# A change to a kernel

A Trainium2 kernel in Tile for eight cores. Each change is traced through the code before it is run; then its result is given, and at the end why.

## The inputs

From the reference program:

~~~python
D_MODEL = 2048
BATCH = 1
SEQ = 256
DEPTH = 1
MIX_WIDTH = D_MODEL
FOURIER_WIDTH = MIX_WIDTH // 2
N_FOURIER_GROUPS = 4
FOURIER_GROUP_DIM = FOURIER_WIDTH // N_FOURIER_GROUPS
ATTN_WIDTH = MIX_WIDTH - FOURIER_WIDTH
HEAD_DIM = 128
N_HEADS = ATTN_WIDTH // HEAD_DIM
WINDOW_DILATIONS = ((128, 1), (512, 4), (2048, 16))
D_FF = 4 * D_MODEL
IN_WIDTH = FOURIER_WIDTH + 3 * ATTN_WIDTH
RMS_EPS = 1e-6
kernel_name = "hybrid_fourier_dilated_alibi_block"
_drawn_inputs = setup_float32
def setup_float32(seed: int = 0) -> dict:
    key = jax.random.key(0)
    ks = jax.random.split(key, 10)
    f32 = jnp.float32
    x = jax.random.normal(ks[0], (BATCH, SEQ, D_MODEL), f32)
    norm_mix_g = 1.0 + 0.02 * jax.random.normal(ks[1], (DEPTH, D_MODEL), f32)
    w_in = jax.random.normal(ks[2], (DEPTH, D_MODEL, IN_WIDTH), f32) * D_MODEL ** -0.5
    w_fourier = jax.random.normal(ks[3], (DEPTH, N_FOURIER_GROUPS, FOURIER_GROUP_DIM, FOURIER_GROUP_DIM), f32) * FOURIER_GROUP_DIM ** -0.5
    w_out = jax.random.normal(ks[4], (DEPTH, MIX_WIDTH, D_MODEL), f32) * MIX_WIDTH ** -0.5
    norm_mlp_g = 1.0 + 0.02 * jax.random.normal(ks[5], (DEPTH, D_MODEL), f32)
    w_up = jax.random.normal(ks[6], (DEPTH, D_MODEL, D_FF), f32) * D_MODEL ** -0.5
    w_down = jax.random.normal(ks[7], (DEPTH, D_FF, D_MODEL), f32) * D_FF ** -0.5
    norm_final_g = 1.0 + 0.02 * jax.random.normal(ks[8], (D_MODEL,), f32)
    return {"x": x, "norm_mix_g": norm_mix_g, "w_in": w_in, "w_fourier": w_fourier,
            "w_out": w_out, "norm_mlp_g": norm_mlp_g, "w_up": w_up, "w_down": w_down,
            "norm_final_g": norm_final_g}
def setup_float32(seed=0):
    import zlib
    import numpy as np
    out = dict(_drawn_inputs(seed))
    spreads = {}
    factors = {'norm_mix_g': 4.899, 'norm_mlp_g': 3.251, 'norm_final_g': 2.863}
    for name, (base, spread) in spreads.items():
        noise = np.random.default_rng([zlib.crc32(name.encode()), seed]).standard_normal(out[name].shape)
        drawn = base * np.exp(spread * noise) if base else spread * noise
        out[name] = __import__('jax').numpy.asarray(drawn.astype(out[name].dtype))
    for name, factor in factors.items():
        out[name] = (out[name] * factor).astype(out[name].dtype)
    return out
def setup_inputs():
    return {k: jnp.asarray(v).astype(jnp.bfloat16) for k, v in setup_float32(0).items()}
~~~

## The kernel

This version passes the check below.

~~~python
import math
import ml_dtypes
import numpy as np
import concourse.bass as bass
from concourse import mybir
from concourse.libnrt import logical_to_physical_core_id, PhysicalAddress
from concourse.replica_groups import get_dma_mask_from_physical
F32 = mybir.dt.float32
BF16 = mybir.dt.bfloat16
ALU = mybir.AluOpType
ACTF = mybir.ActivationFunctionType
AX = mybir.AxisListType
ENG = mybir.EngineType
EPS = 1e-6
SEQ = 256
ACT_SET = 6
GROUPS = [list(range(8))]
def input_shard_spec():
    c8 = ("core_a", "core_b", "hbm")
    cols = ("hbm", "core_a", "core_b")
    return {
        "x": (None, None, "hbm"),
        "norm_mix_g": (None, "hbm"),
        "w_in": (None, "hbm", None),
        "w_fourier": (None, ("core_a", "core_b"), None, "hbm"),
        "w_out": (None, None, cols),
        "norm_mlp_g": (None, cols),
        "w_up": (None, None, c8),
        "w_down": (None, c8, None),
    }
def _tables():
    s = np.arange(SEQ)
    ang = 2.0 * np.pi * ((s[:, None] * s[None, :]) % SEQ) / SEQ
    cs = np.stack([np.cos(ang) / 16.0, np.sin(ang) / 16.0], axis=1)
    cs = cs.reshape(2, 128, 2, SEQ).transpose(1, 0, 2, 3)
    dist = np.abs(s[:, None] - s[None, :])
    count = (dist <= 64).astype(np.float64) + (dist % 4 == 0) + (dist % 16 == 0)
    bias = np.empty((8, 128, 2, SEQ))
    for h in range(8):
        b = np.where(count > 0, -(2.0 ** -(h + 1)) * dist, -1e30)
        bias[h] = b.reshape(2, 128, SEQ).transpose(1, 0, 2)
    count = count.reshape(2, 128, SEQ).transpose(1, 0, 2)
    bf = ml_dtypes.bfloat16
    return (
        np.ascontiguousarray(cs).astype(bf),
        np.ascontiguousarray(bias).astype(bf),
        np.ascontiguousarray(count).astype(bf),
    )
def kernel(tc, ins, outs):
    nc = tc.nc
    with (
        tc.sbuf_pool(name="sb", bufs=1) as sb,
        tc.psum_pool(name="ps", bufs=1) as ps,
    ):
        _body(tc, nc, ins, outs[0], sb, ps)
def _body(tc, nc, ins, out, sb, ps):
    pe, act, dve, pool, sp = nc.tensor, nc.scalar, nc.vector, nc.gpsimd, nc.sync
    def T(shape, name, dtype=BF16):
        return sb.tile(shape, dtype, name=name)
    def P(bank, shape, dtype=F32):
        return ps.tile(shape, dtype, name=f"p{bank}", tag=f"bank{bank}")
    def after(dma, *insts):
        for i in insts:
            tc.add_manual_dep(
                dma.ins,
                i.ins.name,
                mybir.DependencyInfo(mybir.DependencyClass.Sync, mybir.DependencyReason.DATA),
                reason="load pacing",
            )
        return dma
    cs_d, bias_d, cnt_d = (
        nc.inline_tensor(t, name=n) for t, n in zip(_tables(), ("cs_tab", "bias_tab", "cnt_tab"))
    )
    x = T([128, 2, 1024], "x")
    xT = T([128, 8, SEQ], "xT")
    grow = T([32, 128], "grow")
    gT = T([128, 10], "gT", F32)
    ident = T([128, 128], "ident")
    ident32 = T([128, 128], "ident32", F32)
    ones = T([128, 128], "ones")
    ones32 = T([128, 128], "ones32", F32)
    wq, wk, wu_, wv = (T([128, 8, 256], n) for n in ("wq", "wk", "wu_", "wv"))
    bias = T([128, 2, SEQ], "bias")
    cnt = T([128, 2, SEQ], "cnt")
    cs = T([128, 2, 2, SEQ], "cs")
    wf = T([128, 2, 128], "wf")
    wo = T([128, 16, 256], "wo")
    wup = T([128, 2, 4, 2, 1024], "wup")
    wdn = T([128, 4, 8, 512], "wdn")
    g3 = T([64, 512], "g3")
    ssp = T([128, 2], "ssp", F32)
    ssall = T([128, 8, 2], "ssall", F32)
    r_q = T([128, SEQ], "r_q", F32)
    r_k = T([128, SEQ], "r_k", F32)
    r_u = T([128, 2, SEQ], "r_u")
    r_v = T([128, 2, 128], "r_v")
    yf_all = T([128, 8, SEQ], "yf_all")
    ya_all = T([128, 8, SEQ], "ya_all")
    hg_all = [T([128, 8, SEQ], f"hg_all{i}") for i in range(2)]
    ss2_all = T([128, 8, 2], "ss2_all", F32)
    hres = T([128, 2, SEQ], "hres")
    rs = [[T([128, 512], f"rs{t}{c}") for c in range(4)] for t in range(2)]
    fin = [[T([64, 8, 256], f"fin{t}{h}") for h in range(2)] for t in range(2)]
    shared = [ssall, r_q, r_k, r_u, r_v, yf_all, ya_all, *hg_all, ss2_all, hres]
    shared += [*rs[0], *rs[1], *fin[0], *fin[1]]
    S = dict(
        (n, i)
        for i, n in enumerate(
            ["ss", "q", "k", "u", "v", "yf", "ya", "h0", "h1", "ss2", "hres"]
            + [f"rs{t}{c}" for t in range(2) for c in range(4)]
            + [f"f{t}{h}" for t in range(2) for h in range(2)]
        )
    )
    with (
        tc.manual_schedule(),
        tc.collective(replica_groups=GROUPS, shared_outs=[t[:] for t in shared], sems=len(S)) as cc,
    ):
        def gather(name, dst, src, pattern="R p f -> S p R f", **kw):
            inc = cc.remote_dma_broadcast_einops(
                dst, src, remote_sem=cc.sems[S[name]], repeat=pattern, **kw
            )
            cc.wait_inc(cc.sems[S[name]], inc, acquire=[dst])
        def a2a(name, dst, src, pattern):
            inc = cc.remote_dma_broadcast_einops(
                dst, src, remote_sem=cc.sems[S[name]], rearrange=pattern
            )
            cc.wait_inc(cc.sems[S[name]], inc, acquire=[dst])
        chain = []
        def ld(out_, in_, *gates, depth=2):
            i = sp.dma_start(out=out_, in_=in_)
            g = list(gates)
            if depth and len(chain) >= depth:
                g.append(chain[-depth])
            after(i, *g)
            chain.append(i)
            return i
        act.add_instruction(
            mybir.InstLoadActFuncSet(act_func_set_id=ACT_SET, name=nc.get_next_instruction_name())
        )
        xv = ins["x"][0].rearrange("(t p) d -> p t d", p=128)
        for t in range(2):
            act.dma_start(out=x[:, t, :], in_=xv[:, t, :])
        act.dma_start(out=grow[0:8, :], in_=ins["norm_mix_g"].rearrange("o (k p) -> (o k) p", p=128))
        act.dma_start(out=grow[8:10, :], in_=ins["norm_mlp_g"].rearrange("o (k p) -> (o k) p", p=128))
        pid_s = sp.partition_id()
        pair_s = sp.snap(pid_s // 2)
        wi = ins["w_in"][0].rearrange("(k p) c -> p k c", p=128)
        def load_w(tile, base, *gates, depth=2):
            return ld(tile[:], wi[:, :, bass.ds(pair_s * 256 + base, 256)], *gates, depth=depth)
        load_w(wq, 1024)
        load_w(wk, 2048)
        warm = T([128, 512], "warm")
        dve.memset(warm[:], 0.0)
        def fill(bank, n, cols=512):
            p = P(bank, [128, 512])
            for _ in range(n):
                pe.matmul(p[:, 0:cols], lhsT=warm[:, 0:128], rhs=warm[:, 0:cols], start=True, stop=True)
        fill(7, 5)
        dve.memset(ones32[:], 1.0)
        dve.memset(ones[:], 1.0)
        epst = T([128, 1], "epst", F32)
        dve.memset(epst[:], EPS)
        pool.affine_select(
            out=ident32[:], in_=ones32[:], pattern=[[-1, 128]], compare_op=ALU.is_equal,
            fill=0.0, base=0, channel_multiplier=1,
        )
        dve.tensor_copy(ident[:], ident32[:])
        pid_v = dve.partition_id()
        par_v = dve.snap(pid_v % 2)
        oth_v = dve.snap((pid_v + 1) % 2)
        quart_v = dve.snap(pid_v // 2)
        def inv_sqrt(dst, ssum):
            n = dst.shape[0]
            act.activation(dst[:], ssum[:], ACTF.Ln, scale=1.0 / 2048.0, bias=epst[0:n, :])
            act.activation(dst[:], dst[:], ACTF.Exp, scale=-0.5)
        scr = T([128, 1024], "scr")
        scr2 = T([128, 1024], "scr2")
        ssq = T([128, 3], "ssq", F32)
        act.activation(scr[:], x[:, 0, :], ACTF.Square, accum_out=ssp[:, 0:1])
        act.activation(scr[:, 0:512], x[:, 1, 0:512], ACTF.Square, accum_out=ssq[:, 1:2])
        dve.scalar_tensor_tensor(
            scr2[:, 0:512], x[:, 1, 512:1024], 1.0, x[:, 1, 512:1024], ALU.mult, ALU.mult,
            accum_out=ssq[:, 2:3],
        )
        s_ev = dve.tensor_tensor(ssp[:, 1:2], ssq[:, 1:2], ssq[:, 2:3], ALU.add)
        gather("ss", ssall[:], ssp[:])
        ld(bias[:], bias_d[bass.ds(pid_s, 1)].rearrange("o p t k -> (o p) t k"), s_ev)
        load_w(wu_, 0)
        ld(wf[:], ins["w_fourier"][0, 0].rearrange("(k p) e -> p k e", p=128), depth=3)
        ld(cs[:], cs_d[:], depth=3)
        load_w(wv, 3072)
        ld(cnt[:], cnt_d[:])
        wov = ins["w_out"][0].rearrange("(k p) c -> p k c", p=128)
        ld(wo[:, 0:8, :], wov[:, 0:8, :])
        ld(wo[:, 8:16, :], wov[:, 8:16, :])
        wupv = ins["w_up"][0].rearrange("(h q c p) f -> p c q h f", h=2, q=4, c=2, p=128)
        for c in range(2):
            for q in range(4):
                ld(wup[:, c, q, :, :], wupv[:, c, q, :, :])
        wdv = ins["w_down"][0].rearrange("(k p) (c n) -> p c k n", p=128, c=4)
        for c in range(4):
            for hh in range(2):
                ld(wdn[:, c, hh * 4:hh * 4 + 4, :], wdv[:, c, hh * 4:hh * 4 + 4, :])
        g3v = ins["norm_final_g"].rearrange("(c o f) -> c o f", c=4, o=1)
        for c in range(4):
            ld(g3[c * 16:(c + 1) * 16, :], g3v[c].to_broadcast([16, 512]))
        gps = P(6, [128, 16], BF16)
        xps = [P(0, [128, 4, SEQ], BF16), P(1, [128, 4, SEQ], BF16)]
        for t in range(2):
            for k in range(8):
                pe.transpose(
                    xps[k // 4][:, k % 4, t * 128:(t + 1) * 128], x[:, t, k * 128:(k + 1) * 128], ident[:]
                )
            if t == 0:
                pe.transpose(gps[:, 0:10], grow[0:10, :], ident[0:10, 0:10])
                fill(7, 1)
        fill(7, 2)
        dve.tensor_copy(gT[:], gps[:, 0:10])
        for k in range(8):
            if k in (1, 4, 6):
                act.activation(xT[:, k, :], xps[k // 4][:, k % 4, :], ACTF.Copy, scale=gT[:, k:k + 1])
            else:
                dve.tensor_scalar(xT[:, k, :], xps[k // 4][:, k % 4, :], gT[:, k:k + 1], None, ALU.mult)
        sst = T([128, 2], "sst", F32)
        dve.tensor_tensor(sst[:], ssall[:, 0, :], ssall[:, 1, :], ALU.add)
        inv = T([128, 2], "inv", F32)
        inv_sqrt(inv, sst)
        dinv = T([128, 2, 128], "dinv", F32)
        for t in range(2):
            dve.tensor_scalar(dinv[:, t, :], ident32[:], inv[:, t:t + 1], None, ALU.mult)
        xres = T([128, 2, 256], "xres")
        dve.tensor_copy(xres[:], x[:, :, bass.ds(quart_v * 256, 256)])
        def proj_T(bank, w):
            p = P(bank, [128, 2, SEQ])
            for j in range(2):
                for k in range(8):
                    pe.matmul(
                        p[:, j, :], lhsT=w[:, k, j * 128:(j + 1) * 128], rhs=xT[:, k, :],
                        start=(k == 0), stop=(k == 7),
                    )
            return p
        q_ps = proj_T(2, wq)
        ips = P(6, [128, SEQ])
        for t in range(2):
            pe.matmul(
                ips[:, t * 128:(t + 1) * 128], lhsT=ones32[:], rhs=dinv[:, t, :], start=True, stop=True,
            )
        invb = T([128, 1, SEQ], "invb", F32)
        dve.tensor_copy(invb[:, 0, :], ips[:])
        invb2 = invb[:].to_broadcast([128, 2, SEQ])
        q_own, q_snd, k_own, k_snd = (T([128, 1, SEQ], n, F32) for n in ("q_own", "q_snd", "k_own", "k_snd"))
        qs = 128.0 ** -0.5
        dve.scalar_tensor_tensor(q_snd[:], q_ps[:, bass.ds(oth_v, 1), :], qs, invb[:], ALU.mult, ALU.mult)
        dve.scalar_tensor_tensor(q_own[:], q_ps[:, bass.ds(par_v, 1), :], qs, invb[:], ALU.mult, ALU.mult)
        k_ps = proj_T(3, wk)
        dve.tensor_tensor(k_snd[:], k_ps[:, bass.ds(oth_v, 1), :], invb[:], ALU.mult)
        dve.tensor_tensor(k_own[:], k_ps[:, bass.ds(par_v, 1), :], invb[:], ALU.mult)
        u_ps = proj_T(4, wu_)
        um = T([128, 2, SEQ], "um")
        dve.tensor_tensor(um[:], u_ps[:], invb2, ALU.mult)
        ab_ps = P(7, [128, 2, 256])
        for m in range(2):
            for n in range(2):
                for k in range(2):
                    pe.matmul(
                        ab_ps[:, m, n * 128:(n + 1) * 128], lhsT=cs[:, k, n, m * 128:(m + 1) * 128],
                        rhs=wf[:, k, :], start=(k == 0), stop=(k == 1),
                    )
        ab = T([128, 2, 256], "ab")
        act.activation(ab[:, :, 0:128], ab_ps[:, :, 0:128], ACTF.Copy)
        act.activation(ab[:, :, 128:256], ab_ps[:, :, 128:256], ACTF.Copy, scale=-1.0)
        vm = T([128, 2, 2, 128], "vm")
        s_ps = [P(t, [128, SEQ]) for t in range(2)]
        for t in range(2):
            pe.matmul(s_ps[t][:], lhsT=ident[:], rhs=bias[:, t, :], start=True, stop=False)
        def scores():
            qT = T([128, SEQ], "qT", F32)
            kT = T([128, SEQ], "kT", F32)
            dve.tensor_tensor(qT[:], q_own[:, 0, :], r_q[:], ALU.add)
            dve.tensor_tensor(kT[:], k_own[:, 0, :], r_k[:], ALU.add)
            for t in range(2):
                pe.matmul(
                    s_ps[t][:], lhsT=qT[:, t * 128:(t + 1) * 128], rhs=kT[:], start=False, stop=True,
                )
        def project_v():
            v_ps = P(5, [128, 2, 256])
            for t in range(2):
                for k in range(8):
                    pe.matmul(
                        v_ps[:, t, :], lhsT=xT[:, k, t * 128:(t + 1) * 128], rhs=wv[:, k, :],
                        start=(k == 0), stop=(k == 7),
                    )
                act.activation(
                    vm[:, :, t, :], v_ps[:, t, :].rearrange("p (h d) -> p h d", h=2), ACTF.Copy,
                    scale=inv[:, t:t + 1],
                )
        project_v()
        for arm in tc.SwitchCoreId([ENG.Pool], n=128):
            base = arm.logical - arm.logical % 8
            rank = arm.logical % 8
            peer = logical_to_physical_core_id(base + (rank ^ 1))
            pa = PhysicalAddress.from_phys(peer)
            mask = get_dma_mask_from_physical(arm.pa.phys, peer)
            other = 1 - rank % 2
            to = dict(pid=pa.pnc, routing_id=pa.rid, dma_engine_mask=mask)
            cc.remote_dma(r_q[:], q_snd[:, 0, :], remote_sem=cc.sems[S["q"]], **to)
            cc.remote_dma(r_k[:], k_snd[:, 0, :], remote_sem=cc.sems[S["k"]], **to)
            cc.remote_dma(r_u[:], um[:], remote_sem=cc.sems[S["u"]], **to)
            cc.remote_dma(r_v[:], vm[:, other, :, :], remote_sem=cc.sems[S["v"]], **to)
        for n, tl in (("q", r_q), ("k", r_k), ("u", r_u), ("v", r_v)):
            cc.wait_inc(cc.sems[S[n]], 16, acquire=[tl[:]])
        scores()
        nm = T([128, 2], "nm", F32)
        den = T([128, 2], "den", F32)
        p_ = T([128, 2, SEQ], "p_")
        pm = T([128, 2, SEQ], "pm")
        pn = T([128, 2, SEQ], "pn")
        for t in range(2):
            dve.tensor_reduce(nm[:, t:t + 1], s_ps[t][:], AX.X, ALU.max, negate=True)
            act.activation(p_[:, t, :], s_ps[t][:], ACTF.Exp, bias=nm[:, t:t + 1])
        uT = T([128, 2, SEQ], "uT")
        dve.tensor_tensor(uT[:], um[:], r_u[:], ALU.add)
        for t in range(2):
            dve.scalar_tensor_tensor(
                pm[:, t, :], p_[:, t, :], 1.0, cnt[:, t, :], ALU.mult, ALU.mult,
                accum_out=den[:, t:t + 1],
            )
            dve.reciprocal(den[:, t:t + 1], den[:, t:t + 1])
            dve.tensor_scalar(pn[:, t, :], pm[:, t, :], den[:, t:t + 1], None, ALU.mult)
        v = T([128, 2, 128], "v")
        dve.tensor_tensor(
            v[:], vm[:, bass.ds(par_v, 1), :, :].rearrange("p o j t -> p (o j) t"), r_v[:], ALU.add
        )
        pq_ps = P(6, [128, 2, 256])
        pq = T([128, 2, 256], "pq")
        for t in range(2):
            for m in range(2):
                pe.matmul(
                    pq_ps[:, t, :], lhsT=uT[:, m, t * 128:(t + 1) * 128], rhs=ab[:, m, :],
                    start=(m == 0), stop=(m == 1),
                )
        act.activation(pq[:], pq_ps[:], ACTF.Copy)
        pt_ps = P(3, [128, 2, SEQ], BF16)
        for t in range(2):
            for kt in range(2):
                pe.transpose(
                    pt_ps[:, kt, t * 128:(t + 1) * 128], pn[:, t, kt * 128:(kt + 1) * 128], ident[:]
                )
        pT = T([128, 2, SEQ], "pT")
        act.activation(pT[:, 0, :], pt_ps[:, 0, :], ACTF.Copy)
        dve.tensor_copy(pT[:, 1, :], pt_ps[:, 1, :])
        yf_ps = P(2, [128, SEQ])
        for t in range(2):
            for n in range(2):
                pe.matmul(
                    yf_ps[:], lhsT=pq[:, t, n * 128:(n + 1) * 128], rhs=cs[:, t, n, :],
                    start=(t == 0 and n == 0), stop=(t == 1 and n == 1),
                )
        yf = T([128, SEQ], "yf")
        act.activation(yf[:], yf_ps[:], ACTF.Copy)
        gather("yf", yf_all[:], yf[:])
        o_ps = P(7, [128, SEQ])
        for kt in range(2):
            pe.matmul(o_ps[:], lhsT=v[:, kt, :], rhs=pT[:, kt, :], start=(kt == 0), stop=(kt == 1))
        ya = T([128, SEQ], "ya")
        dve.tensor_copy(ya[:], o_ps[:])
        gather("ya", ya_all[:], ya[:])
        h_ps = [P(4, [128, SEQ]), P(5, [128, SEQ])]
        def wo_part(c, part, last):
            src = ya_all if part else yf_all
            for r in range(8):
                pe.matmul(
                    h_ps[c][:], lhsT=wo[:, part * 8 + r, c * 128:(c + 1) * 128], rhs=src[:, r, :],
                    start=False, stop=(last and r == 7),
                )
        for c in range(2):
            for t in range(2):
                pe.matmul(
                    h_ps[c][:, t * 128:(t + 1) * 128], lhsT=xres[:, t, c * 128:(c + 1) * 128], rhs=ident[:],
                    start=(t == 0), stop=False,
                )
            wo_part(c, 0, False)
        fill(6, 4)
        hg = [T([128, SEQ], f"hg{c}") for c in range(2)]
        hb = [T([128, SEQ], f"hb{c}") for c in range(2)]
        hsq = [T([128, SEQ], f"hsq{c}") for c in range(2)]
        for c in range(2):
            wo_part(c, 1, True)
            dve.tensor_scalar(hg[c][:], h_ps[c][:], gT[:, 8 + c:9 + c], None, ALU.mult)
            gather(f"h{c}", hg_all[c][:], hg[c][:])
            act.activation(hsq[c][:], h_ps[c][:], ACTF.Square)
            act.activation(hb[c][:], h_ps[c][:], ACTF.Copy)
        fill(6, 10)
        a_ps = [P(b, [128, 2, SEQ]) for b in (0, 1, 2, 3)]
        aT = T([128, 8, SEQ], "aT")
        def up(c, q, h, f):
            pe.matmul(
                a_ps[f // 2][:, f % 2, :], lhsT=wup[:, c, q, h, f * 128:(f + 1) * 128],
                rhs=hg_all[c][:, q * 2 + h, :], start=(c == 0 and q == 0 and h == 0 and f % 2 == 0),
                stop=(c == 1 and q == 3 and h == 1 and f % 2 == 1),
            )
        for q in range(4):
            for h in range(2):
                for f in range(8):
                    up(0, q, h, f)
        ht_ps = P(6, [128, 2, SEQ], BF16)
        for t in range(2):
            for c in range(2):
                pe.transpose(
                    ht_ps[:, t, c * 128:(c + 1) * 128], hb[c][:, t * 128:(t + 1) * 128], ident[:]
                )
        hs = T([128, 2, SEQ], "hs")
        act.activation(hs[:], ht_ps[:], ACTF.Copy)
        s2_ps = P(7, [128, 2])
        for t in range(2):
            for c in range(2):
                pe.matmul(
                    s2_ps[:, t:t + 1], lhsT=hsq[c][:, t * 128:(t + 1) * 128], rhs=ones[:, 0:1],
                    start=(c == 0), stop=(c == 1),
                )
        s2 = T([128, 2], "s2", F32)
        act.activation(s2[:], s2_ps[:], ACTF.Copy)
        gather("ss2", ss2_all[:], s2[:])
        a2a("hres", hres[:], hs[:], "R (S a) t f -> S (R a) t f")
        for p2 in range(4):
            for q in range(4):
                for h in range(2):
                    for f in (2 * p2, 2 * p2 + 1):
                        up(1, q, h, f)
            ap = a_ps[p2][:]
            ar = T([128, 2, SEQ], f"ar{p2}", F32)
            act.activation(ar[:], ap, ACTF.Relu)
            dve.tensor_tensor(aT[:, 2 * p2:2 * p2 + 2, :], ap, ar[:], ALU.mult)
        sc2 = T([128, 2], "sc2", F32)
        dve.tensor_reduce(sc2[:], ss2_all[:].rearrange("p r t -> p t r"), AX.X, ALU.add)
        dve.tensor_scalar(sc2[:], sc2[:], 1.0 / 2048.0, EPS, ALU.mult, ALU.add)
        rs2 = T([128, 2], "rs2", F32)
        dve.reciprocal(rs2[:], sc2[:])
        sel = T([128, 112], "sel")
        dve.memset(sel[:], 0.0)
        e16 = T([128, 16], "e16", F32)
        dve.tensor_reduce(e16[:], ident32[:].rearrange("p (r a) -> p a r", a=16), AX.X, ALU.add)
        dve.tensor_copy(sel[:, 48:64], e16[:])
        selr = T([128, 2, 2, 2, 16], "selr")
        dve.tensor_copy(
            selr[:], ident[:].rearrange("p (c0 b c1 a) -> p b c1 c0 a", c0=2, b=2, c1=2, a=16)
        )
        gsum = T([64, 4, 16], "gsum", F32)
        for c in range(4):
            dve.tensor_copy(gsum[:, c, :], e16[0:64, :])
        f_ps = [None, None]
        banks = [4, 5, 6, 7]
        def down(p, t, c, ks):
            for k in ks:
                pe.matmul(
                    p[:], lhsT=aT[:, k, t * 128:(t + 1) * 128], rhs=wdn[:, c, k, :],
                    start=(k == 0), stop=(k == 7),
                )
        def down_out(p, t, c):
            d = T([128, 512], f"dn{t}{c}")
            if c % 2 == 0:
                dve.tensor_scalar(d[:], p[:], rs2[:, t:t + 1], None, ALU.mult)
            else:
                act.activation(d[:], p[:], ACTF.Copy, scale=rs2[:, t:t + 1])
            a2a(f"rs{t}{c}", rs[t][c][:], d[:], "R (S a) f -> S (R a) f")
        def fin_start(t):
            f_ps[t] = P(0 if t == 0 else 1, [64, 512])
            for b in range(2):
                pe.matmul(
                    f_ps[t][:, b * 256:(b + 1) * 256],
                    lhsT=selr[:, b].rearrange("p x y a -> p (x y a)"),
                    rhs=hres[:, t, :], start=(b == 0), stop=False,
                )
        def fin_add(t, c, last):
            pe.matmul(
                f_ps[t][:], lhsT=sel[:, 48 - 16 * c:112 - 16 * c], rhs=rs[t][c][:],
                start=False, stop=last,
            )
        def fin_norm(t):
            fs = T([64, 512], f"fs{t}")
            fss = T([64, 1], f"fss{t}", F32)
            act.activation(fs[:], f_ps[t][:], ACTF.Square, accum_out=fss[:])
            g_ps = P(2 + t, [64, 1])
            pe.matmul(g_ps[:], lhsT=gsum[:].rearrange("p c a -> p (c a)"), rhs=fss[:], start=True, stop=True)
            fi = T([64, 1], f"fi{t}", F32)
            inv_sqrt(fi, g_ps)
            for h in range(2):
                fo = T([64, 256], f"fo{t}{h}")
                cols = slice(h * 256, (h + 1) * 256)
                dve.scalar_tensor_tensor(
                    fo[:], f_ps[t][:, cols], fi[:, 0:1], g3[:, cols], ALU.mult, ALU.mult
                )
                gather(f"f{t}{h}", fin[t][h][:], fo[:])
                for c in range(4):
                    (sp if c % 2 == 0 else act).dma_start(
                        out=out[
                            0, t * 128:(t + 1) * 128, c * 512 + h * 256:c * 512 + (h + 1) * 256
                        ].rearrange("(r a) f -> a r f", a=16),
                        in_=fin[t][h][c * 16:(c + 1) * 16, :, :],
                    )
        d0 = [P(banks[c], [128, 512]) for c in range(4)]
        for c in range(4):
            down(d0[c], 0, c, range(6))
        for c in range(4):
            down(d0[c], 0, c, range(6, 8))
            down_out(d0[c], 0, c)
        fin_start(0)
        fin_start(1)
        for c in range(4):
            p = P(banks[c], [128, 512])
            down(p, 1, c, range(8))
            down_out(p, 1, c)
            if c == 0:
                for cc0 in range(4):
                    fin_add(0, cc0, cc0 == 3)
                fin_norm(0)
            elif c > 1:
                fin_add(1, c - 2, False)
        for c in (2, 3):
            fin_add(1, c, c == 3)
        fin_norm(1)
~~~

## The check

Each version is built for the chip and then run in the instruction-level simulator with its race detector on. The run must end, and the outputs must be finite and agree with the reference within bounds. A version can fail by a data race, a semaphore race, a deadlock, NaN or inf, wrong values, a read of memory that it has not written, or a refusal by the build. The simulator fills memory that was never written with NaN and refuses most reads of bytes that still belong to an earlier tile. Tile gives a tile its slot at its first write; tiles of one tag take their slots in the order in which the code first writes them, while other ready work may be reordered; a deadlock over slots is found when the kernel is built.

## Change 1, to the kernel above

~~~diff
--- before.py
+++ after.py
@@ -126,7 +126,7 @@
             )
             cc.wait_inc(cc.sems[S[name]], inc, acquire=[dst])
         chain = []
-        def ld(out_, in_, *gates, depth=2):
+        def ld(out_, in_, *gates, depth=0):
             i = sp.dma_start(out=out_, in_=in_)
             g = list(gates)
             if depth and len(chain) >= depth:
@@ -140,13 +140,13 @@
         xv = ins["x"][0].rearrange("(t p) d -> p t d", p=128)
         for t in range(2):
             act.dma_start(out=x[:, t, :], in_=xv[:, t, :])
-        act.dma_start(out=grow[0:8, :], in_=ins["norm_mix_g"].rearrange("o (k p) -> (o k) p", p=128))
-        act.dma_start(out=grow[8:10, :], in_=ins["norm_mlp_g"].rearrange("o (k p) -> (o k) p", p=128))
+        sp.dma_start(out=grow[0:8, :], in_=ins["norm_mix_g"].rearrange("o (k p) -> (o k) p", p=128))
+        sp.dma_start(out=grow[8:10, :], in_=ins["norm_mlp_g"].rearrange("o (k p) -> (o k) p", p=128))
         pid_s = sp.partition_id()
         pair_s = sp.snap(pid_s // 2)
         wi = ins["w_in"][0].rearrange("(k p) c -> p k c", p=128)
-        def load_w(tile, base, *gates, depth=2):
-            return ld(tile[:], wi[:, :, bass.ds(pair_s * 256 + base, 256)], *gates, depth=depth)
+        def load_w(tile, base, *gates, k=slice(0, 8)):
+            return ld(tile[:, k, :], wi[:, k, bass.ds(pair_s * 256 + base, 256)], *gates)
         load_w(wq, 1024)
         load_w(wk, 2048)
         warm = T([128, 512], "warm")
@@ -178,32 +178,23 @@
         ssq = T([128, 3], "ssq", F32)
         act.activation(scr[:], x[:, 0, :], ACTF.Square, accum_out=ssp[:, 0:1])
         act.activation(scr[:, 0:512], x[:, 1, 0:512], ACTF.Square, accum_out=ssq[:, 1:2])
-        dve.scalar_tensor_tensor(
+        sq_ev = dve.scalar_tensor_tensor(
             scr2[:, 0:512], x[:, 1, 512:1024], 1.0, x[:, 1, 512:1024], ALU.mult, ALU.mult,
             accum_out=ssq[:, 2:3],
         )
-        s_ev = dve.tensor_tensor(ssp[:, 1:2], ssq[:, 1:2], ssq[:, 2:3], ALU.add)
+        dve.tensor_tensor(ssp[:, 1:2], ssq[:, 1:2], ssq[:, 2:3], ALU.add)
         gather("ss", ssall[:], ssp[:])
-        ld(bias[:], bias_d[bass.ds(pid_s, 1)].rearrange("o p t k -> (o p) t k"), s_ev)
+        ld(bias[:], bias_d[bass.ds(pid_s, 1)].rearrange("o p t k -> (o p) t k"), sq_ev)
         load_w(wu_, 0)
-        ld(wf[:], ins["w_fourier"][0, 0].rearrange("(k p) e -> p k e", p=128), depth=3)
-        ld(cs[:], cs_d[:], depth=3)
-        load_w(wv, 3072)
-        ld(cnt[:], cnt_d[:])
+        ld(wf[:], ins["w_fourier"][0, 0].rearrange("(k p) e -> p k e", p=128))
+        ld(cs[:], cs_d[:])
         wov = ins["w_out"][0].rearrange("(k p) c -> p k c", p=128)
-        ld(wo[:, 0:8, :], wov[:, 0:8, :])
-        ld(wo[:, 8:16, :], wov[:, 8:16, :])
         wupv = ins["w_up"][0].rearrange("(h q c p) f -> p c q h f", h=2, q=4, c=2, p=128)
-        for c in range(2):
-            for q in range(4):
-                ld(wup[:, c, q, :, :], wupv[:, c, q, :, :])
         wdv = ins["w_down"][0].rearrange("(k p) (c n) -> p c k n", p=128, c=4)
-        for c in range(4):
-            for hh in range(2):
-                ld(wdn[:, c, hh * 4:hh * 4 + 4, :], wdv[:, c, hh * 4:hh * 4 + 4, :])
-        g3v = ins["norm_final_g"].rearrange("(c o f) -> c o f", c=4, o=1)
-        for c in range(4):
-            ld(g3[c * 16:(c + 1) * 16, :], g3v[c].to_broadcast([16, 512]))
+        def load_wo(q, *gates):
+            ld(wo[:, q * 4:q * 4 + 4, :], wov[:, q * 4:q * 4 + 4, :], *gates)
+        def load_up(c, q, *gates, **kw):
+            ld(wup[:, c, q, :, :], wupv[:, c, q, :, :], *gates, **kw)
         gps = P(6, [128, 16], BF16)
         xps = [P(0, [128, 4, SEQ], BF16), P(1, [128, 4, SEQ], BF16)]
         for t in range(2):
@@ -250,14 +241,20 @@
         invb2 = invb[:].to_broadcast([128, 2, SEQ])
         q_own, q_snd, k_own, k_snd = (T([128, 1, SEQ], n, F32) for n in ("q_own", "q_snd", "k_own", "k_snd"))
         qs = 128.0 ** -0.5
-        dve.scalar_tensor_tensor(q_snd[:], q_ps[:, bass.ds(oth_v, 1), :], qs, invb[:], ALU.mult, ALU.mult)
+        q_ev = dve.scalar_tensor_tensor(q_snd[:], q_ps[:, bass.ds(oth_v, 1), :], qs, invb[:], ALU.mult, ALU.mult)
         dve.scalar_tensor_tensor(q_own[:], q_ps[:, bass.ds(par_v, 1), :], qs, invb[:], ALU.mult, ALU.mult)
+        load_w(wv, 3072, q_ev, k=slice(0, 4))
         k_ps = proj_T(3, wk)
-        dve.tensor_tensor(k_snd[:], k_ps[:, bass.ds(oth_v, 1), :], invb[:], ALU.mult)
+        k_ev = dve.tensor_tensor(k_snd[:], k_ps[:, bass.ds(oth_v, 1), :], invb[:], ALU.mult)
         dve.tensor_tensor(k_own[:], k_ps[:, bass.ds(par_v, 1), :], invb[:], ALU.mult)
+        load_w(wv, 3072, k_ev, k=slice(4, 8))
+        ld(cnt[:], cnt_d[:])
+        load_wo(0)
         u_ps = proj_T(4, wu_)
         um = T([128, 2, SEQ], "um")
-        dve.tensor_tensor(um[:], u_ps[:], invb2, ALU.mult)
+        u_ev = dve.tensor_tensor(um[:], u_ps[:], invb2, ALU.mult)
+        load_wo(1, u_ev)
+        load_wo(2)
         ab_ps = P(7, [128, 2, 256])
         for m in range(2):
             for n in range(2):
@@ -290,10 +287,11 @@
                         v_ps[:, t, :], lhsT=xT[:, k, t * 128:(t + 1) * 128], rhs=wv[:, k, :],
                         start=(k == 0), stop=(k == 7),
                     )
-                act.activation(
+                v_ev = act.activation(
                     vm[:, :, t, :], v_ps[:, t, :].rearrange("p (h d) -> p h d", h=2), ACTF.Copy,
                     scale=inv[:, t:t + 1],
                 )
+            load_wo(3, v_ev)
         project_v()
         for arm in tc.SwitchCoreId([ENG.Pool], n=128):
             base = arm.logical - arm.logical % 8
@@ -363,7 +361,8 @@
         for kt in range(2):
             pe.matmul(o_ps[:], lhsT=v[:, kt, :], rhs=pT[:, kt, :], start=(kt == 0), stop=(kt == 1))
         ya = T([128, SEQ], "ya")
-        dve.tensor_copy(ya[:], o_ps[:])
+        ya_ev = dve.tensor_copy(ya[:], o_ps[:])
+        load_up(0, 0, ya_ev)
         gather("ya", ya_all[:], ya[:])
         h_ps = [P(4, [128, SEQ]), P(5, [128, SEQ])]
         def wo_part(c, part, last):
@@ -386,11 +385,21 @@
         hsq = [T([128, SEQ], f"hsq{c}") for c in range(2)]
         for c in range(2):
             wo_part(c, 1, True)
-            dve.tensor_scalar(hg[c][:], h_ps[c][:], gT[:, 8 + c:9 + c], None, ALU.mult)
+            hg_ev = dve.tensor_scalar(hg[c][:], h_ps[c][:], gT[:, 8 + c:9 + c], None, ALU.mult)
             gather(f"h{c}", hg_all[c][:], hg[c][:])
             act.activation(hsq[c][:], h_ps[c][:], ACTF.Square)
             act.activation(hb[c][:], h_ps[c][:], ACTF.Copy)
         fill(6, 10)
+        load_up(0, 1, hg_ev)
+        for q in range(2, 4):
+            load_up(0, q, depth=2)
+        for q in range(4):
+            load_up(1, q, depth=2)
+        for c in range(4):
+            for hh in range(2):
+                ld(wdn[:, c, hh * 4:hh * 4 + 4, :], wdv[:, c, hh * 4:hh * 4 + 4, :], depth=2)
+        g3r = T([4, 512], "g3r")
+        ld(g3r[:], ins["norm_final_g"].rearrange("(c f) -> c f", c=4), depth=2)
         a_ps = [P(b, [128, 2, SEQ]) for b in (0, 1, 2, 3)]
         aT = T([128, 8, SEQ], "aT")
         def up(c, q, h, f):
@@ -436,18 +445,25 @@
         dve.tensor_scalar(sc2[:], sc2[:], 1.0 / 2048.0, EPS, ALU.mult, ALU.add)
         rs2 = T([128, 2], "rs2", F32)
         dve.reciprocal(rs2[:], sc2[:])
-        sel = T([128, 112], "sel")
+        sel = T([128, 68], "sel")
         dve.memset(sel[:], 0.0)
         e16 = T([128, 16], "e16", F32)
         dve.tensor_reduce(e16[:], ident32[:].rearrange("p (r a) -> p a r", a=16), AX.X, ALU.add)
-        dve.tensor_copy(sel[:, 48:64], e16[:])
-        selr = T([128, 2, 2, 2, 16], "selr")
-        dve.tensor_copy(
-            selr[:], ident[:].rearrange("p (c0 b c1 a) -> p b c1 c0 a", c0=2, b=2, c1=2, a=16)
-        )
-        gsum = T([64, 4, 16], "gsum", F32)
+        dve.tensor_copy(sel[:].rearrange("p (a c) -> p a c", c=4)[:, 0:16, 3], e16[:])
+        selr = T([128, 2, 16, 2, 2], "selr")
+        for b in range(2):
+            dve.tensor_copy(
+                selr[:, b].rearrange("p a y x -> p x y a"),
+                ident[:].rearrange("p (x b y a) -> p b x y a", x=2, b=2, y=2, a=16)[:, b],
+            )
+        b16 = T([64, 16], "b16", F32)
+        dve.tensor_reduce(b16[:], ident32[0:64, 0:64].rearrange("p (a c) -> p a c", c=4), AX.X, ALU.add)
+        e4 = T([4, 16, 4], "e4")
+        for a in range(16):
+            dve.tensor_copy(e4[:, a, :], ident[0:4, 0:4])
+        gsum = T([64, 16, 4], "gsum", F32)
         for c in range(4):
-            dve.tensor_copy(gsum[:, c, :], e16[0:64, :])
+            dve.tensor_copy(gsum[:, :, c], b16[:])
         f_ps = [None, None]
         banks = [4, 5, 6, 7]
         def down(p, t, c, ks):
@@ -468,20 +484,22 @@
             for b in range(2):
                 pe.matmul(
                     f_ps[t][:, b * 256:(b + 1) * 256],
-                    lhsT=selr[:, b].rearrange("p x y a -> p (x y a)"),
+                    lhsT=selr[:, b].rearrange("p a y x -> p (a y x)"),
                     rhs=hres[:, t, :], start=(b == 0), stop=False,
                 )
         def fin_add(t, c, last):
             pe.matmul(
-                f_ps[t][:], lhsT=sel[:, 48 - 16 * c:112 - 16 * c], rhs=rs[t][c][:],
+                f_ps[t][:], lhsT=sel[:, 3 - c:67 - c], rhs=rs[t][c][:],
                 start=False, stop=last,
             )
+        fss_t = [T([64, 1], f"fss{t}", F32) for t in range(2)]
+        def fin_square(t):
+            fs = T([64, 512], f"fs{t}")
+            act.activation(fs[:], f_ps[t][:], ACTF.Square, accum_out=fss_t[t][:])
         def fin_norm(t):
-            fs = T([64, 512], f"fs{t}")
-            fss = T([64, 1], f"fss{t}", F32)
-            act.activation(fs[:], f_ps[t][:], ACTF.Square, accum_out=fss[:])
-            g_ps = P(2 + t, [64, 1])
-            pe.matmul(g_ps[:], lhsT=gsum[:].rearrange("p c a -> p (c a)"), rhs=fss[:], start=True, stop=True)
+            fss = fss_t[t]
+            g_ps = P(3 - t, [64, 1])
+            pe.matmul(g_ps[:], lhsT=gsum[:].rearrange("p a c -> p (a c)"), rhs=fss[:], start=True, stop=True)
             fi = T([64, 1], f"fi{t}", F32)
             inv_sqrt(fi, g_ps)
             for h in range(2):
@@ -491,31 +509,35 @@
                     fo[:], f_ps[t][:, cols], fi[:, 0:1], g3[:, cols], ALU.mult, ALU.mult
                 )
                 gather(f"f{t}{h}", fin[t][h][:], fo[:])
-                for c in range(4):
-                    (sp if c % 2 == 0 else act).dma_start(
-                        out=out[
-                            0, t * 128:(t + 1) * 128, c * 512 + h * 256:c * 512 + (h + 1) * 256
-                        ].rearrange("(r a) f -> a r f", a=16),
-                        in_=fin[t][h][c * 16:(c + 1) * 16, :, :],
-                    )
+                (sp if h == 0 else act).dma_start(
+                    out=out[0, t * 128:(t + 1) * 128, :].rearrange(
+                        "(r a) (c g f) -> g (a c) r f", a=16, c=4, g=2
+                    )[h],
+                    in_=fin[t][h][:],
+                )
+        g3_ps = P(2, [64, 512])
+        pe.matmul(g3_ps[:], lhsT=e4[:].rearrange("p a c -> p (a c)"), rhs=g3r[:], start=True, stop=True)
         d0 = [P(banks[c], [128, 512]) for c in range(4)]
         for c in range(4):
             down(d0[c], 0, c, range(6))
         for c in range(4):
             down(d0[c], 0, c, range(6, 8))
             down_out(d0[c], 0, c)
+        act.activation(g3[:], g3_ps[:], ACTF.Copy)
         fin_start(0)
         fin_start(1)
         for c in range(4):
             p = P(banks[c], [128, 512])
             down(p, 1, c, range(8))
             down_out(p, 1, c)
-            if c == 0:
+            if c == 1:
                 for cc0 in range(4):
                     fin_add(0, cc0, cc0 == 3)
+                fin_square(0)
+            elif c == 2:
                 fin_norm(0)
-            elif c > 1:
-                fin_add(1, c - 2, False)
-        for c in (2, 3):
+                fin_add(1, 0, False)
+        for c in (1, 2, 3):
             fin_add(1, c, c == 3)
+        fin_square(1)
         fin_norm(1)
~~~

### Trace

1. The diff in order.
 - `ld`: default `depth` 2 becomes 0. The two `grow` loads move from ACT to SP. `load_w` gains a `k` slice.
 - The `bias` gate becomes `sq_ev`. The loads of `wv`, `cnt`, `wo`, `wup` and `wdn` move later in the text, gated by `q_ev`, `k_ev`, `u_ev`, `v_ev`, `ya_ev`, `hg_ev`. The `g3` broadcast loads go, and `g3r [4,512]` is loaded.
 - `sel` shrinks to `[128,68]`, `selr` becomes `[128,2,16,2,2]`, `gsum` becomes `[64,16,4]`; `b16` and `e4` are new.
 - `fin_start` and `fin_add` use the new layouts. `fin_square` is split out of `fin_norm`. `g_ps` moves to bank `3 - t`.
 - Each output store becomes one DMA per `(t, h)`. `g3_ps` in bank 2 makes `g3` through PE and ACT.
 - The last loop starts the t=0 finish at c=1 and c=2.

2. Is every moved load written ahead of its first reader?
 - `wv`: `k=slice(0,4)` and `slice(4,8)` cover 8 planes, both before `project_v()`.
 - `wo`: `load_wo(0)`, `(1)`, `(2)` and, inside `project_v`, `(3)` cover rows 0-3, 4-7, 8-11, 12-15. `wo_part` comes later.
 - `cnt` precedes the `pm` operation.
 - `wup`: `load_up(0,0)`, `(0,1)`, `(0,2..3)`, `(1,0..3)` make eight pieces, all before the first `up`.
 - `wdn`: eight pieces, before `down`.
 Each reader therefore has an earlier writer that Tile tracks.

3. Can an SP gate wait for something that needs a later SP load?
 - `bias` waits for `sq_ev`, which needs `x`, loaded on ACT.
 - The first `wv` half waits for `q_ev`: it needs `wq`, `xT` (with `grow`, now first on SP), `invb` and the `ss` exchange. `wq` is issued before `bias`.
 - The second half waits for `k_ev`, which needs `wk`, issued earlier.
 - `load_wo(1, u_ev)` needs `wu_`, already issued.
 - `load_wo(3, v_ev)` needs both `wv` halves, already issued. `v_ev` is the t=1 activation.
 - `load_up(0, 0, ya_ev)` needs `cnt`, `bias` and the pair exchange, all earlier.
 - `load_up(0, 1, hg_ev)` holds the c=1 event and needs the `wo` quarters and the `yf` and `ya` gathers, none of which needs a later SP load.
 With `depth=2`, `load_up(0,2)` takes `chain[-2]`, which is `load_up(0,0)`; later ones take the DMA two back. Every edge points backwards, so no cycle forms.

4. Does dropping the depth gates lose a data dependency? `after` in `ld` has the reason "load pacing", and the destination tiles are written only once per region. Consumer waits come from tile accesses, not from the chain. More DMAs are in flight at once: `wu_`, `wf` and `cs` go out behind `bias`. The Trainium skill warns that a semaphore shared by two in-flight DMAs can be met early. The lane assignment belongs to the builder and no printed line shares such a semaphore by hand. This remains as residual risk only.

5. New selector `sel`. The view `"p (a c) -> p a c"` with c=4 splits 68 into 17 by 4. Positions 4a+3, for a=0..15, receive `e16[p,a]`, which is 1 when p%16 equals a. `lhsT=sel[:, 3 - c:67 - c]` has column j at position j+3-c.
 - c=0: columns 3..66; j=4a hits 4a+3.
 - c=3: columns 0..63; j=4a+3 hits 4a+3.
 For other j the position is not 3 mod 4 and holds the memset zero. Output partition is 4a+c, width 64. A bf16 operand starting at an odd element is aligned to its 2 bytes, which the Trainium skill's operand start alignment rule requires.

6. `selr`: the input view indexes column 64x+32b+16y+a. The output view stores it at `[b, a, y, x]`, flattened to 4a+2y+x. In the old code the c0 and c1 of the same column split went to c=2·c1+c0, so x is c0, y is c1, and 2y+x is the same c. The matmul row is now 4a+c, agreeing with step 5. Each copy has one partition dim and three free dims (2,2,16) on both sides, so shapes agree.

7. `gsum`: `b16[p,a]` sums four identity columns 4a..4a+3, hence 1 when p//4 equals a. Copied to all four c, `gsum[p, 4a+c]` groups the four column blocks of one token. Old code grouped p%16 under 16c+a; the new grouping matches 4a+c. Both matmul operands are fp32.

8. `g3`: `e4[p,a,c]` is 1 when p equals c, for p in 0..3. `g3_ps[4a+c]` is therefore `g3r[c]`, the 512 gains for block c. K=4 with both operands at partition 0; output is 64 by 512 fp32, exactly one 2 KiB bank. The ACT copy to bf16 keeps bf16 gains exactly. `g3` is written before `fin_norm` reads it, and `e4` and `g3r` are written before the matmul.

9. PSUM slots.
 - Bank 2 runs `q_ps`, `yf_ps`, `a_ps[2]`, `g3_ps`, then `g_ps` for t=1.
 - Bank 3 runs `k_ps`, `pt_ps`, `a_ps[3]`, then `g_ps` for t=0.
 - Banks 0 and 1 pass from `a_ps` to `f_ps`.
 Does `g3_ps` wait on something behind it? Its predecessor's last readers are the `ar` activation and the `aT` multiply, both earlier. Its own reader sits on ACT after the odd t=0 `down_out`s, which need only `rs2` and `d0`, with `down` on PE not needing bank 2. No slot cycle.

10. Accumulation in `f_ps[t]`: b=0 starts with True and clears the bank; b=1 writes the other columns with clear bits, overwriting them; then four adds. For t=0, adds 0..3 run at c=1. For t=1, add 0 runs at c=2, nothing at c=3, then 1, 2, 3 with `stop` on 3. Each block is added once. `fin_square(0)` follows the complete t=0 sum and `fin_square(1)` the complete t=1 sum.

11. Could the new order of exchanges stall? The text order is now rs10, rs11, rs12, f00, f01, rs13. f00 needs only the four rs0 exchanges and hres, all started earlier on every core. The ACT store of `fin[0][1]` stands before the c=3 `down_out` on ACT and waits for f01 from all cores; each core's f01 follows its own `inv_sqrt` and DVE product, which stand before that store. No core's f01 depends on rs13, so ACT is released. The PE add at c=1 waits for rs03, issued before the loop.

12. Output store: the rows are 16r+a and the columns 512c+256g+f. In `(a c)`, a steps 2048 and c steps 512, with 4·512 = 2048, so the merge is one uniform step with 64 entries. `[h]` picks g, giving `[64, 8, 256]` against `fin[t][h][:]`. Partition 4a+c of the gathered tile holds block c of token a of rank r, so the data lands in the same place as the old 16c+a scheme. The four stores cover every `(t, g)` once.

13. Space: growth is about 1 KiB for `g3r` plus small tiles, with `sel` smaller. No sum is needed.

14. Weighing: the riskiest new access is the PE-built `g3` and the changed row order 4a+c, used jointly by `sel`, `selr`, `gsum`, `g3` and the store. Steps 5 to 8 and 12 give the same order in all five, and `"(r a) (c g f) -> g (a c) r f"` closes it. The SP gates point only backwards. What remains is how the builder handles the larger number of DMAs in flight. The forecast is a pass.

Verdict before the run: it passes the check (chance of passing: 88 in 100).

### Result

The version passed the check.

## Why change 1 passed

A near version read memory that it had not written, or went out of bounds:

~~~text
concourse.bass_interp.WorkerFailure: Worker process crashed during simulation: 1 (exit code 1), 2 (exit code 1), 3 (exit code 1), 4 (exit code 1), 5 (exit code 1), 6 (exit code 1), 7 (exit code 1), 8 (exit code 1)
Worker 1 raised ValueError: g3_119: access pattern [[2048, 16], [1, 2048]] at element offset 0, with 2-byte elements, spans bytes [0, 4096) of each partition, counted from the tensor's first byte there, but the tensor's bytes there are [0, 1024). On trn2 a run past the end does not wrap into the next partition: it lands on whatever is allocated after the tensor in the same one. Keep the access inside the tensor, or allocate one tensor that covers the whole range
[cut]
~~~

From that version to this one:

~~~diff
--- before.py
+++ after.py
@@ -192,5 +192,4 @@
         wupv = ins["w_up"][0].rearrange("(h q c p) f -> p c q h f", h=2, q=4, c=2, p=128)
         wdv = ins["w_down"][0].rearrange("(k p) (c n) -> p c k n", p=128, c=4)
-        g3v = ins["norm_final_g"].rearrange("(o c f) -> o c f", o=1, c=4)
         def load_wo(q, *gates):
             ld(wo[:, q * 4:q * 4 + 4, :], wov[:, q * 4:q * 4 + 4, :], *gates)
@@ -400,5 +399,6 @@
             for hh in range(2):
                 ld(wdn[:, c, hh * 4:hh * 4 + 4, :], wdv[:, c, hh * 4:hh * 4 + 4, :], depth=2)
-        ld(g3[:].rearrange("(a c) f -> a c f", c=4), g3v.to_broadcast([16, 4, 512]), depth=2)
+        g3r = T([4, 512], "g3r")
+        ld(g3r[:], ins["norm_final_g"].rearrange("(c f) -> c f", c=4), depth=2)
         a_ps = [P(b, [128, 2, SEQ]) for b in (0, 1, 2, 3)]
         aT = T([128, 8, SEQ], "aT")
@@ -459,4 +459,7 @@
         b16 = T([64, 16], "b16", F32)
         dve.tensor_reduce(b16[:], ident32[0:64, 0:64].rearrange("p (a c) -> p a c", c=4), AX.X, ALU.add)
+        e4 = T([4, 16, 4], "e4")
+        for a in range(16):
+            dve.tensor_copy(e4[:, a, :], ident[0:4, 0:4])
         gsum = T([64, 16, 4], "gsum", F32)
         for c in range(4):
@@ -496,5 +499,5 @@
         def fin_norm(t):
             fss = fss_t[t]
-            g_ps = P(2 + t, [64, 1])
+            g_ps = P(3 - t, [64, 1])
             pe.matmul(g_ps[:], lhsT=gsum[:].rearrange("p a c -> p (a c)"), rhs=fss[:], start=True, stop=True)
             fi = T([64, 1], f"fi{t}", F32)
@@ -513,4 +516,6 @@
                     in_=fin[t][h][:],
                 )
+        g3_ps = P(2, [64, 512])
+        pe.matmul(g3_ps[:], lhsT=e4[:].rearrange("p a c -> p (a c)"), rhs=g3r[:], start=True, stop=True)
         d0 = [P(banks[c], [128, 512]) for c in range(4)]
         for c in range(4):
@@ -519,4 +524,5 @@
             down(d0[c], 0, c, range(6, 8))
             down_out(d0[c], 0, c)
+        act.activation(g3[:], g3_ps[:], ACTF.Copy)
         fin_start(0)
         fin_start(1)
~~~

The near version broke on the gain tile `g3`, whose partitions are now ordered 4a+c. The near version filled it with `ld(g3[:].rearrange("(a c) f -> a c f", c=4), ...)`, which splits the partition axis. `g3` is [64, 512] in bf16, so a row is 1024 bytes. A step of c is one row of 512 elements, and c and f merge into `[1, 2048]`. That run covers 4096 bytes, as the message says: "spans bytes [0, 4096)" against "[0, 1024)".

The rule is in the message and in the Trainium skill's SBUF and DMA pages: partitions come from dim 0 alone, and a later step stays in the same partition and runs past the row.

This version fills `g3` without addressing partitions through a later dim. `ld(g3r[:], ...)` loads four plain partitions, and `e4[:, a, :]` makes sixteen copies of the 4 by 4 identity. The matmul with `lhsT=e4[:].rearrange("p a c -> p (a c)")` puts block c on partition 4a+c, and `act.activation(g3[:], g3_ps[:], ACTF.Copy)` fills all 64 rows before `fin_norm` reads them. The output store's `(a c)` merge is on the DRAM side, while its SBUF side is the plain `fin[t][h][:]`. The original loaded four slices of 16 partitions each.

The trace in hindsight. Step 8 decided it: it followed `e4`, `g3r` and `g3_ps` to a full `g3` before the first read, and step 12 closed the store. Step 11 is false where it says "f00 needs only the four rs0 exchanges and hres": `fo` also reads `g3[:, cols]`, which comes from `g3r` over SP, and `fi`, which needs `gsum`. Both are written earlier in the text, so no stall follows. The remaining numbers recount correctly, including 17 by 4 for `sel` and bank `3 - t`. Step 4 left the semaphores behind more DMAs in flight to the builder; the pass settles that doubt for the simulator, and no chip run is shown.

To carry over. When a change reorders the partitions of a tile, check every SBUF-side access for a `rearrange` that splits the partition axis: partitions come from dim 0 alone, so build the repeat by separate slices or a selector matmul.
